# A change to a kernel

A Trainium2 kernel in Tile for eight cores. Each change is traced through the code before it is run; then its result is given, and at the end why.

## The inputs

From the reference program:

~~~python
D_MODEL = 1024
BATCH = 1
SEQ = 512
DEPTH = 1
CHUNK = 64
Q_BLOCK = 128
SB_HEADS = 8
SB_HEAD_DIM = 64
SB_WIDTH = SB_HEADS * SB_HEAD_DIM
RET_HEADS = 4
RET_KEY_DIM = 128
RET_VALUE_DIM = 128
RET_QK_WIDTH = RET_HEADS * RET_KEY_DIM
RET_V_WIDTH = RET_HEADS * RET_VALUE_DIM
D_FF = 4 * D_MODEL
RMS_EPS = 1e-6
GN_EPS = 1e-5
ROPE_BASE = 10000.0
SPLIT_SIZES = (SB_WIDTH, SB_WIDTH, SB_WIDTH,
               RET_QK_WIDTH, RET_QK_WIDTH, RET_V_WIDTH, RET_V_WIDTH,
               D_MODEL, D_MODEL)
SPLIT_POINTS = tuple(int(p) for p in np.cumsum(SPLIT_SIZES)[:-1])
W_IN_COLS = int(sum(SPLIT_SIZES))
kernel_name = "sandwich_macaron_stickbreak_retention_hybrid"
_drawn_inputs = setup_float32
def setup_float32(seed: int = 0) -> dict:
    key = jax.random.key(0)
    ks = jax.random.split(key, 20)
    def dense(k, fan_in, fan_out):
        return jax.random.normal(k, (DEPTH, fan_in, fan_out), jnp.float32) * fan_in ** -0.5
    def gain(k):
        return 1.0 + 0.02 * jax.random.normal(k, (DEPTH, D_MODEL), jnp.float32)
    return {
        "x": jax.random.normal(ks[0], (BATCH, SEQ, D_MODEL), jnp.float32),
        "g_ffn1_pre": gain(ks[1]),
        "g_ffn1_post": gain(ks[2]),
        "w_ffn1_gate": dense(ks[3], D_MODEL, D_FF),
        "w_ffn1_up": dense(ks[4], D_MODEL, D_FF),
        "w_ffn1_down": dense(ks[5], D_FF, D_MODEL),
        "g_mix_pre": gain(ks[6]),
        "w_in": dense(ks[7], D_MODEL, W_IN_COLS),
        "w_proj_sb": dense(ks[8], SB_WIDTH, D_MODEL),
        "w_proj_ret": dense(ks[9], RET_V_WIDTH, D_MODEL),
        "w_out": dense(ks[10], D_MODEL, D_MODEL),
        "g_mix_post": gain(ks[11]),
        "g_ffn2_pre": gain(ks[12]),
        "g_ffn2_post": gain(ks[13]),
        "w_ffn2_gate": dense(ks[14], D_MODEL, D_FF),
        "w_ffn2_up": dense(ks[15], D_MODEL, D_FF),
        "w_ffn2_down": dense(ks[16], D_FF, D_MODEL),
    }
def setup_float32(seed=0):
    import zlib
    import numpy as np
    out = dict(_drawn_inputs(seed))
    spreads = {}
    factors = {'g_ffn1_pre': 2.904,
     'g_ffn1_post': 4.391,
     'g_mix_post': 11.022,
     'g_ffn2_pre': 19.849,
     'g_ffn2_post': 33.831}
    for name, (base, spread) in spreads.items():
        noise = np.random.default_rng([zlib.crc32(name.encode()), seed]).standard_normal(out[name].shape)
        drawn = base * np.exp(spread * noise) if base else spread * noise
        out[name] = __import__('jax').numpy.asarray(drawn.astype(out[name].dtype))
    for name, factor in factors.items():
        out[name] = (out[name] * factor).astype(out[name].dtype)
    return out
def setup_inputs():
    return {k: jnp.asarray(v).astype(jnp.bfloat16) for k, v in setup_float32(0).items()}
~~~

## The kernel

This version passes the check below. Lines that stand in the diff are not repeated here, as marked.

~~~python
from contextlib import ExitStack
import ml_dtypes
import numpy as np
import concourse.bass as bass
from concourse import mybir
BF = mybir.dt.bfloat16
F32 = mybir.dt.float32
AF = mybir.ActivationFunctionType
OP = mybir.AluOpType
M8 = ("core_a", "core_b", "hbm")
GROUPS = [list(range(8))]
# ... lines 12 to 17 stand in the diff
    return {
        "w_ffn1_gate": col, "w_ffn1_up": col, "w_ffn1_down": row,
        "w_ffn2_gate": col, "w_ffn2_up": col, "w_ffn2_down": row,
        "w_proj_sb": col, "w_proj_ret": col, "w_out": row,
    }
def _tables():
    bf = ml_dtypes.bfloat16
    p = np.arange(128)
    ident = np.eye(128)
    rot = np.zeros((128, 128))
    rot[np.arange(64) + 64, np.arange(64)] = -1.0
    rot[np.arange(64), np.arange(64) + 64] = 1.0
    hide = np.where(p[None, :] >= p[:, None], -1e30, 0.0)
    sel = np.zeros((128, 2, 32))
    for q2 in range(2):
        sel[p, q2, q2 * 16 + p % 16] = 1.0
    small = np.concatenate([rot, hide, sel.reshape(128, -1)], 1)
    grp = (p[:, None] % 16 == p[None, :] % 16).astype(np.float32) / 1024.0
    pos = np.arange(512)
    inv = 10000.0 ** (-(np.arange(64) / 64.0))
    ang = inv[:, None] * pos[None, :]
    cos = np.concatenate([np.cos(ang)] * 2, 0)
    sin = np.concatenate([np.sin(ang)] * 2, 0)
    per = np.zeros((8, 128, 256 + NB * 384))
    for core in range(8):
        head, par = core // 2, core % 2
        lg = np.log(1.0 - 2.0 ** (-5.0 - head))
        c = np.arange(64)
        for w in range(4):
            d = (3 - w) * 128 + par * 64 + c[None, :] - p[:, None]
            per[core, :, w * 64:(w + 1) * 64] = np.where(d >= 0, np.exp(np.maximum(d, 0) * lg), 0.0)
        for t in range(NB):
            b = 256 + t * 384
            qp = t * 128 + par * 64 + c
            kp = t * 128 + p
            sc = 128.0 ** -0.5
            per[core, :, b:b + 192] = np.concatenate([cos[:, qp], cos[:, kp] * sc], 1)
            per[core, :, b + 192:b + 384] = np.concatenate([sin[:, qp], sin[:, kp] * sc], 1)
    return ident.astype(bf), small.astype(bf), grp, per.astype(bf)
def kernel(tc, ins, outs):
    nc = tc.nc
    ident_np, small_np, grp_np, per_np = _tables()
    ident_d = nc.inline_tensor(ident_np, name="kident")
    small_d = nc.inline_tensor(small_np, name="ksmall")
    grp_d = nc.inline_tensor(grp_np, name="kgrp")
    per_d = nc.inline_tensor(per_np, name="kper")
    pid = nc.sync.partition_id()
    par64 = (nc.vector.partition_id() % 2) * 64
    hd128 = (pid // 2) * 128
    sb64 = pid * 64
# ... lines 68 to 76 stand in the diff
            if after is not None:
                tc.add_manual_dep(
                    d.ins, after.ins.name,
                    mybir.DependencyInfo(mybir.DependencyClass.Sync, mybir.DependencyReason.DATA),
                    reason="keeps loads out of the exchanges' way")
            return d
        xt = [cst.tile([128, 1024], BF, name=f"xt{t}") for t in range(NB)]
        xrows = ins["x"][0].rearrange("(t p) d -> t p d", p=128)
        load(xt[0][:], xrows[0])
        ident_t = cst.tile([128, 128], BF, name="ident")
# ... lines 87 to 100 stand in the diff
        for t in range(NB):
            nc.gpsimd.memset(left[:, t, (t + 1) * 128:(t + 1) * 128 + 1], 1.0)
        def ffn_weights(i):
            wg = [cst.tile([128, 2, 512], BF, name=f"wg{i}_{c}") for c in range(4)]
            wu = [cst.tile([128, 2, 512], BF, name=f"wu{i}_{c}") for c in range(4)]
            wd = [cst.tile([128, 2, 1024], BF, name=f"wd{i}_{c}", tag=f"wd{c}") for c in range(2)]
            g = ins[f"w_ffn{i}_gate"][0].rearrange("(c k p) f -> c p k f", c=4, p=128)
            u = ins[f"w_ffn{i}_up"][0].rearrange("(c k p) f -> c p k f", c=4, p=128)
            d = ins[f"w_ffn{i}_down"][0].rearrange("(c k p) f -> c p k f", c=2, p=128)
            def gu(c, after=None):
                load(wg[c][:], g[c], after)
                load(wu[c][:], u[c])
            def down(c, after=None):
                load(wd[c][:], d[c], after)
            return (wg, wu, wd), gu, down
        W = {}
        W[1], gu1, down1 = ffn_weights(1)
        W[2], gu2, down2 = ffn_weights(2)
        for c in range(4):
            gu1(c)
        load(xt[2][:], xrows[2])
        for c in range(2):
            down1(c)
        load(xt[3][:], xrows[3])
        win = ins["w_in"][0].rearrange("(k p) f -> p k f", p=128)
        wsb = cst.tile([128, 8, 128], BF, name="wsb")
        wv = cst.tile([128, 8, 192], BF, name="wv")
        wqr = cst.tile([128, 8, 128], BF, name="wqr")
        wkr = cst.tile([128, 8, 128], BF, name="wkr")
        wgr = cst.tile([128, 8, 128], BF, name="wgr")
        wgt = cst.tile([128, 8, 2, 128], BF, name="wgt")
        per = cst.tile([128, per_np.shape[2]], BF, name="per")
        decay = per[:, 0:256].rearrange("p (w c) -> p w c", w=4)
        wps = cst.tile([128, 8, 128], BF, name="wps")
        wpr = cst.tile([128, 4, 128], BF, name="wpr")
        wo = cst.tile([128, 1024], BF, name="wo")
        small = cst.tile([128, small_np.shape[1]], BF, name="small")
        rot, hide = small[:, 0:128], small[:, 128:256]
        sel = small[:, 256:320].rearrange("p (q m) -> p q m", q=2)
        grp = cst.tile([128, 128], F32, name="grp")
        gpost = cst.tile([128, 3, 128], BF, name="gpost")
        xown = cst.tile([128, NB, 128], BF, name="xown")
        xv = ins["x"][0].rearrange("(t S s) (q c) -> S q s t c", t=NB, S=8, q=8)
        def own(*qs):
            for q in qs:
                load(xown[q * 16:(q + 1) * 16], xv[bass.ds(pid, 1), q].squeeze(0))
        load(wsb[:, :, 0:64], win[:, :, bass.ds(sb64, 64)])
        load(small[:], small_d[:, :])
        load(wsb[:, :, 64:128], win[:, :, bass.ds(sb64 + 512, 64)])
        load(grp[:], grp_d[:, :])
        for j, n in enumerate(("g_ffn1_post", "g_mix_post", "g_ffn2_post")):
            load(gpost[:, j, :], ins[n][0].rearrange("(q c) -> q c", q=8).unsqueeze(1).broadcast_to([8, 16, 128]))
        load(wkr[:], win[:, :, bass.ds(hd128 + 2048, 128)])
        own(0, 1, 2)
        load(wqr[:], win[:, :, bass.ds(hd128 + 1536, 128)])
        own(3, 4, 5)
        load(wv[:, :, 0:64], win[:, :, bass.ds(sb64 + 1024, 64)])
        own(6, 7)
        def loads_1(a):
            load(wv[:, :, 64:192], win[:, :, bass.ds(hd128 + 2560, 128)], a)
            load(per[:], per_d[bass.ds(pid, 1)].squeeze(0))
        def loads_2(a):
            load(wgr[:], win[:, :, bass.ds(hd128 + 3072, 128)], a)
        def loads_3(a):
            load(wgt[:, :, 0, :], win[:, :, bass.ds(pid * 128 + 3584, 128)], a)
            load(wgt[:, :, 1, :], win[:, :, bass.ds(pid * 128 + 4608, 128)])
        def loads_4(a):
            ps_v = ins["w_proj_sb"][0].rearrange("(r d) c -> d r c", d=64)
            load(wps[0:64], ps_v, a)
            load(wps[64:128], ps_v)
# ... lines 171 to 188 stand in the diff
        def exchange(src, view=lambda a: a, **kw):
            i = len(used)
            used.append(i)
# ... lines 192 to 517 stand in the diff
~~~

## The check

Each version is built for the chip and then run in the instruction-level simulator with its race detector on. The run must end, and the outputs must be finite and agree with the reference within bounds. A version can fail by a data race, a semaphore race, a deadlock, NaN or inf, wrong values, a read of memory that it has not written, or a refusal by the build. The simulator fills memory that was never written with NaN and refuses most reads of bytes that still belong to an earlier tile. Tile gives a tile its slot at its first write; tiles of one tag take their slots in the order in which the code first writes them, while other ready work may be reordered; a deadlock over slots is found when the kernel is built.

## Change 1, to the kernel above

~~~diff
--- before.py
+++ after.py
@@ -12,6 +12,17 @@
 RMS_EPS = 1e-6
 GN_EPS = 1e-5
 NB = 4
+ORDER = (
+    "nrm.0 nrm.1 pt.0 pt.0 h.0 pt.1 pt.1 h.0 h.0 h.0 h.1 h.0 h.0 h.1 h.0 nrm.2 h.0 h.1 h.1 h.1 nrm.3 "
+    "gains.0 h.1 pt.2 h.1 d.0 h.1 e.0 pt.3 pt.3 d.1 pt.2 e.1 h.2 h.3 h.2 h.2 h.2 h.3 s.0 h.2 h.2 r.0 h.2 "
+    "h.3 s.1 h.2 L1.0 h.3 q.0 h.3 r.1 h.3 h.3 h.3 p.0 d.2 e.2 q.1 L2.0 d.3 e.3 p.1 pq.0 L3.0 L4.0 L5.0 "
+    "L6.0 L7.0 L8.0 L9.0 L10.0 L11.0 s.2 z.0 r.2 pv.0 kq.0 s.3 pq.1 q.2 wt.0 r.3 pp.0 z.1 pr.0 kq.1 pv.1 "
+    "q.3 rs.0 pr.1 wt.1 ga.0 ga.1 gb.1 pp.1 gb.0 p.2 r2.0 p.3 rs.1 r2.1 po.0 po.1 pq.2 pq.3 gb.3 z.2 kq.2 "
+    "z.3 kq.3 pv.3 pr.2 pv.2 pr.3 gb.2 pp.3 pm.1 wt.2 ga.2 pp.2 ga.3 wt.3 pm.0 po2.1 rs.3 rs.2 po2.0 r2.3 "
+    "r2.2 s.1 r.1 po.3 s.0 po.2 r.0 q.1 pm.3 p.1 pm.2 q.0 po2.3 po2.2 p.0 h.1 h.1 h.1 h.1 h.1 h.1 s.2 h.1 "
+    "h.1 r.2 h.0 h.0 h.0 h.0 h.0 q.2 h.0 s.3 h.0 h.0 r.3 p.2 d.1 e.1 d.0 q.3 e.0 h.2 h.2 p.3 h.2 h.2 h.2 "
+    "h.2 h.2 s.0 h.2 h.3 h.3 fin.0 s.1 h.3 h.3 h.3 d.2 e.2 fin.1 h.3 h.3 h.3 d.3 s.2 e.3 fin.2 s.3 fin.3"
+).split()
 def input_shard_spec():
     col = (None, None, M8)
     row = (None, M8, None)
@@ -68,9 +79,9 @@
     with ExitStack() as es:
         cst = es.enter_context(tc.sbuf_pool(name="cst", bufs=1))
         wk = es.enter_context(tc.sbuf_pool(name="wk", bufs=2))
-        psA = es.enter_context(tc.psum_pool(name="psA", bufs=4))
-        psD = es.enter_context(tc.psum_pool(name="psD", bufs=2))
-        psS = es.enter_context(tc.psum_pool(name="psS", bufs=2))
+        ps = es.enter_context(tc.psum_pool(name="ps", bufs=8))
+        def bank(shape, dt=F32):
+            return ps.tile(shape, dt, name="bank", tag="bank")
         es.enter_context(tc.manual_schedule(engines={mybir.EngineType.PE, mybir.EngineType.SP}))
         def load(out, in_, after=None):
             d = nc.sync.dma_start(out=out, in_=in_)
@@ -87,14 +98,14 @@
         load(ident_t[:], ident_d[:, :])
         ident = ident_t[:]
         load(xt[1][:], xrows[1])
-        gr = cst.tile([24, 128], BF, name="gr")
-        for j, n in enumerate(("g_ffn1_pre", "g_mix_pre", "g_ffn2_pre")):
-            nc.scalar.dma_start(out=gr[j * 8:(j + 1) * 8, :], in_=ins[n][0].rearrange("(k p) -> k p", p=128))
         heat = cst.tile([128, 128], BF, name="heat")
         nc.vector.memset(heat[:], 0.0)
         warm = cst.tile([128, 1], F32, name="warm")
         nc.vector.memset(warm[:], 0.0)
         nc.scalar.activation(warm[:], warm[:], AF.Sigmoid)
+        gr = cst.tile([24, 128], BF, name="gr")
+        for j, n in enumerate(("g_ffn1_pre", "g_mix_pre", "g_ffn2_pre")):
+            nc.scalar.dma_start(out=gr[j * 8:(j + 1) * 8, :], in_=ins[n][0].rearrange("(k p) -> k p", p=128))
         nh = cst.tile([128, 1], F32, name="nh")
         nc.gpsimd.memset(nh[:], -0.5)
         left = cst.tile([128, NB, 513], F32, name="left")
@@ -171,18 +182,19 @@
         def loads_5(a):
             load(wpr[:], ins["w_proj_ret"][0].rearrange("(r d) c -> d r c", d=128), a)
             load(wo[:], ins["w_out"][0])
-        dummy = psS.tile([128, 512], F32, name="dummy", tag="S")
+        pe = []
+        def mm(*a, **k):
+            pe[:] = [nc.tensor.matmul(*a, **k)]
+        def tr(*a):
+            pe[:] = [nc.tensor.transpose(*a)]
+        dummy = bank([128, 512])
         for _ in range(34):
-            nc.tensor.matmul(dummy[:, 0:128], lhsT=heat[:], rhs=heat[:], start=True, stop=True)
-        gps = psS.tile([128, 24], BF, name="gps", tag="S")
-        nc.tensor.transpose(gps[:], gr[:], ident[0:24, 0:24])
+            mm(dummy[:, 0:128], lhsT=heat[:], rhs=heat[:], start=True, stop=True)
+        gps = bank([128, 24], BF)
+        tr(gps[:], gr[:], ident[0:24, 0:24])
         gpre = cst.tile([128, 3, 8], F32, name="gpre")
         nc.scalar.copy(gpre[:], gps[:].rearrange("p (j k) -> p j k", j=3))
         gph = cst.tile([128, 3, 128], F32, name="gph")
-        def rstd_of(ms):
-            r = wk.tile([128, 1], F32, name="rstd", tag="rstd", bufs=4)
-            nc.gpsimd.tensor_tensor(r[0:ms.shape[0]], ms, nh[0:ms.shape[0]], OP.pow)
-            return r
         land = [cst.tile([128, 1024], BF, name=f"land{i}") for i in range(7 * NB)]
         cc = es.enter_context(tc.collective(replica_groups=GROUPS, shared_outs=[a[:] for a in land], sems=7 * NB))
         used = []
@@ -192,326 +204,318 @@
             inc = cc.remote_dma_broadcast_einops(view(land[i][:]), src, remote_sem=cc.sems[i], **kw)
             cc.wait_inc(cc.sems[i], inc, acquire=[view(land[i][:])])
             return view(land[i][:])
-        MM = 0.066
-        def first_norm(t, box):
-            ss = wk.tile([128, 2], F32, name="ss2", tag="ss2", bufs=4)
-            junk = wk.tile([128, 1024], BF, name="junk", tag="junk")
-            nc.scalar.activation(junk[:, 0:512], xt[t][:, 0:512], AF.Square, accum_out=ss[:, 0:1])
-            nc.vector.scalar_tensor_tensor(junk[:, 512:], xt[t][:, 512:], 1.0, xt[t][:, 512:], OP.mult, OP.mult,
-                                           accum_out=ss[:, 1:2])
-            ms = wk.tile([128, 1], F32, name="ms", tag="ms", bufs=4)
-            me = wk.tile([128, 1], F32, name="me", tag="me", bufs=4)
-            nc.vector.tensor_scalar(me[:], ss[:, 1:2], 1.0 / 1024, RMS_EPS, OP.mult, OP.add)
-            nc.vector.scalar_tensor_tensor(ms[:], ss[:, 0:1], 1.0 / 1024, me[:], OP.mult, OP.add)
-            r = rstd_of(ms[:])
-            hTs = []
-            for h in range(2):
-                hb = wk.tile([128, 512], BF, name="hb", tag="hb", bufs=4)
-                nc.vector.tensor_scalar(hb[:], xt[t][:, h * 512:(h + 1) * 512], r[:], None, OP.mult)
-                pt = psD.tile([128, 4, 128], BF, name="pt", tag="D")
+        def tmp(name, shape, dt=F32, bufs=2):
+            return wk.tile(shape, dt, name=name, tag=name, bufs=bufs)
+        def rstd_of(ms):
+            r = tmp("rstd", [128, 1], bufs=4)
+            nc.gpsimd.tensor_tensor(r[0:ms.shape[0]], ms, nh[0:ms.shape[0]], OP.pow)
+            return r
+        ksall = cst.tile([64, 512], BF, name="ksall")
+        krall = cst.tile([128, 512], BF, name="krall")
+        vall = cst.tile([128, NB, 192], BF, name="vall")
+        def mean_square(t, split):
+            ss = tmp("ss2", [128, 2], bufs=4)
+            junk = tmp("junk", [128, 1024], BF, bufs=1)
+            ms = tmp("ms", [128, 1], bufs=4)
+            if split:
+                nc.scalar.activation(junk[:, 0:512], xt[t][:, 0:512], AF.Square, accum_out=ss[:, 0:1])
+                nc.vector.scalar_tensor_tensor(junk[:, 512:], xt[t][:, 512:], 1.0, xt[t][:, 512:], OP.mult, OP.mult,
+                                               accum_out=ss[:, 1:2])
+                me = tmp("me", [128, 1], bufs=4)
+                nc.vector.tensor_scalar(me[:], ss[:, 1:2], 1.0 / 1024, RMS_EPS, OP.mult, OP.add)
+                nc.vector.scalar_tensor_tensor(ms[:], ss[:, 0:1], 1.0 / 1024, me[:], OP.mult, OP.add)
+            else:
+                nc.scalar.activation(junk[:], xt[t][:], AF.Square, accum_out=ss[:, 0:1])
+                nc.vector.tensor_scalar(ms[:], ss[:, 0:1], 1.0 / 1024, RMS_EPS, OP.mult, OP.add)
+            return ms
+        class Block:
+            def __init__(self, t):
+                self.t = t
+            def nrm(self):
+                t = self.t
+                r = rstd_of(mean_square(t, t == 0)[:])
+                self.hb = []
+                for h in range(2):
+                    hb = tmp("hb", [128, 512], BF, bufs=4)
+                    nc.vector.tensor_scalar(hb[:], xt[t][:, h * 512:(h + 1) * 512], r[:], None, OP.mult)
+                    self.hb.append(hb)
+                self.hT = []
+            def pt(self):
+                h = len(self.hT)
+                pt = bank([128, 4, 128], BF)
                 for k in range(4):
-                    nc.tensor.transpose(pt[:, k, :], hb[:, k * 128:(k + 1) * 128], ident)
+                    tr(pt[:, k, :], self.hb[h][:, k * 128:(k + 1) * 128], ident)
                 hT = wk.tile([128, 4, 128], BF, name="hT1", tag=f"hT1_{h}", bufs=3)
                 g = gpre[:, 0, 4 * h:4 * h + 4].unsqueeze(2)
                 nc.vector.tensor_tensor(hT[:], pt[:], g.broadcast_to([128, 4, 128]), OP.mult)
-                hTs.append(hT)
-            box.append(lambda k: hTs[k // 4][:, k % 4, :])
-            yield 8 * MM, 1.0
-        def ffn(i, rhs, box, outer_k=False):
-            wg, wu, wd = W[i]
-            act = wk.tile([128, 4, 128], BF, name="act", tag="act")
-            def mm(ps, m, j, k):
-                w = (wg, wu)[j][k // 2]
-                nc.tensor.matmul(ps[:, m % 2, j, :], lhsT=w[:, k % 2, m * 128:(m + 1) * 128], rhs=rhs(k),
-                                 start=(k == 0 and (not outer_k or (m % 2 == 0 and j == 0))), stop=(k == 7),
-                                 skip_group_check=outer_k)
-            def evac(ps, b):
-                sg = wk.tile([128, 2, 128], BF, name="sg", tag="sg")
-                nc.scalar.activation(sg[:], ps[:, :, 0, :], AF.Sigmoid)
-                sw = wk.tile([128, 2, 128], F32, name="sw", tag="sw")
-                nc.vector.tensor_tensor(sw[:], sg[:], ps[:, :, 0, :], OP.mult)
-                nc.vector.tensor_tensor(act[:, 2 * b:2 * b + 2, :], sw[:], ps[:, :, 1, :], OP.mult)
-            def gu_tile():
-                return psA.tile([128, 2, 2, 128], F32, name="gu", tag="A")
-            if outer_k:
-                ps = [gu_tile(), gu_tile()]
-                for c in range(4):
-                    for m in range(4):
+                self.hT.append(hT)
+                self.rhs = lambda k: self.hT[k // 4][:, k % 4, :]
+                self.ffn = 1
+                self.step = 0
+            def mm(self, gu, m, j, k, outer):
+                w = W[self.ffn][j][k // 2]
+                mm(gu[:, m % 2, j, :], lhsT=w[:, k % 2, m * 128:(m + 1) * 128], rhs=self.rhs(k),
+                                 start=(k == 0 and (not outer or (m % 2 == 0 and j == 0))), stop=(k == 7),
+                                 skip_group_check=outer)
+            def evac(self, gu):
+                sg = tmp("sg", [128, 2, 128], BF)
+                nc.scalar.activation(sg[:], gu[:, :, 0, :], AF.Sigmoid)
+                sw = tmp("sw", [128, 2, 128])
+                nc.vector.tensor_tensor(sw[:], sg[:], gu[:, :, 0, :], OP.mult)
+                act = tmp("act", [128, 2, 128], BF, bufs=6)
+                nc.vector.tensor_tensor(act[:], sw[:], gu[:, :, 1, :], OP.mult)
+                self.act.append(act)
+            def h(self):
+                i, self.step = self.step, self.step + 1
+                if i == 0:
+                    self.act, self.gu = [], []
+                if self.ffn == 1 and self.t < 2:
+                    c, b = divmod(i, 2)
+                    if c == 0:
+                        self.gu.append(bank([128, 2, 2, 128]))
+                    for m in (2 * b, 2 * b + 1):
                         for j in range(2):
                             for k in (2 * c, 2 * c + 1):
-                                mm(ps[m // 2], m, j, k)
-                        if c == 3 and m % 2:
-                            evac(ps[m // 2], m // 2)
-                    yield 16 * MM, (1.1 if c == 3 else 1.6 - 16 * MM)
-            else:
-                for b in range(2):
-                    ps1 = gu_tile()
-                    for m in (2 * b, 2 * b + 1):
-                        for j in range(2):
-                            for k in range(8):
-                                mm(ps1, m, j, k)
-                        if m % 2:
-                            evac(ps1, b)
-                        yield 16 * MM, (1.1 if m == 3 else 0)
-            src = wk.tile([128, 1024], BF, name="src", tag="src")
-            for n in range(2):
-                pd = psD.tile([128, 512], F32, name="pd", tag="D")
+                                self.mm(self.gu[b], m, j, k, True)
+                    if c == 3:
+                        self.evac(self.gu[b])
+                else:
+                    m, j = divmod(i, 2)
+                    if i % 4 == 0:
+                        self.gu.append(bank([128, 2, 2, 128]))
+                    for k in range(8):
+                        self.mm(self.gu[-1], m, j, k, False)
+                    if i % 4 == 3:
+                        self.evac(self.gu[-1])
+            def drain(self, n, pd):
+                if n == 0:
+                    self.src = tmp("src", [128, 1024], BF)
+                    nc.scalar.copy(self.src[:, 0:512], pd[:])
+                else:
+                    nc.vector.tensor_copy(self.src[:, 512:], pd[:])
+                    self.rcv = exchange(self.src[:], rearrange="R (S s) f -> S (R s) f")
+            def down(self, n):
+                pd = bank([128, 512])
                 for k in range(4):
-                    nc.tensor.matmul(pd[:], lhsT=act[:, k, :], rhs=wd[k // 2][:, k % 2, n * 512:(n + 1) * 512],
+                    mm(pd[:], lhsT=self.act[k // 2][:, k % 2, :],
+                                     rhs=W[self.ffn][2][k // 2][:, k % 2, n * 512:(n + 1) * 512],
                                      start=(k == 0), stop=(k == 3))
-                drain(src[:, n * 512:(n + 1) * 512], pd, n)
-                if n == 1:
-                    box.append(a2a(src))
-                yield 16 * MM, (3.2 if n else 0)
-        def drain(dst, pd, n):
-            if n == 0:
-                nc.scalar.copy(dst, pd[:])
-            else:
-                nc.vector.tensor_copy(dst, pd[:])
-        def a2a(src):
-            return exchange(src[:], rearrange="R (S s) f -> S (R s) f")
-        def stat(src, pcol, eps):
-            junk = wk.tile([128, 128], BF, name="junk2", tag="junk2")
-            ss = wk.tile([128, 1], F32, name="ss", tag="ss", bufs=4)
-            nc.scalar.activation(junk[:], src, AF.Square, accum_out=ss[:])
-            nc.tensor.matmul(pcol, lhsT=grp[:], rhs=ss[:], start=True, stop=True)
-            ms = wk.tile([128, 1], F32, name="ms", tag="ms", bufs=4)
-            nc.vector.tensor_scalar(ms[:], pcol, eps, None, OP.add)
-            return rstd_of(ms[:])
-        def residual(rcv, j, eps, xprev, odt, box, hook=None):
-            ps = psS.tile([128, 512], F32, name="sum", tag="S")
-            for q2 in range(2):
-                for g in range(4):
-                    q = 2 * g + q2
-                    last = nc.tensor.matmul(ps[32 * g:32 * g + 32, 0:128], lhsT=sel[:, q2, :],
-                                            rhs=rcv[:, q * 128:(q + 1) * 128], start=(q2 == 0), stop=(q2 == 1),
-                                            tile_position=(0, 32 * g))
-            if hook:
-                hook(last)
-            yield 4 * MM, 0.6
-            r = stat(ps[:, 0:128], ps[:, 128:129], eps)
-            t1 = wk.tile([128, 128], F32, name="t1", tag="t1")
-            nc.vector.scalar_tensor_tensor(t1[:], ps[:, 0:128], r[:], gph[:, j, :], OP.mult, OP.mult)
-            xn = wk.tile([128, 128], odt, name="xn", tag=f"xn{j}", bufs=4)
-            nc.vector.tensor_tensor(xn[:], t1[:], xprev, OP.add)
-            box.append(xn)
-            yield MM, 2.0
-        def to_all(xn, j, box, hook=None):
-            ps = psS.tile([128, 512], F32, name="st2", tag="S")
-            r = stat(xn[:], ps[:, 0:1], RMS_EPS)
-            hb = wk.tile([128, 128], BF, name="hb2", tag="hb2")
-            nc.vector.tensor_scalar(hb[:], xn[:], r[:], None, OP.mult)
-            yield MM, 1.1
-            pt = psS.tile([128, 8, 16], BF, name="pt2", tag="S")
-            nc.tensor.transpose(pt[:].rearrange("p k r -> p (k r)"), hb[:], ident)
-            mine = wk.tile([128, 8, 16], BF, name="mine", tag="mine")
-            last = nc.vector.tensor_tensor(mine[:], pt[:], gpre[:, j, :].unsqueeze(2).broadcast_to([128, 8, 16]),
-                                           OP.mult)
-            every = exchange(mine[:], view=lambda a: a.rearrange("p (R k r) -> p R k r", R=8, k=8),
-                             repeat="R p k r -> S p R k r")
-            if hook:
-                hook(last)
-            box.append(every)
-            yield MM, 2.8
-        ksall = cst.tile([64, 512], BF, name="ksall")
-        krall = cst.tile([128, 512], BF, name="krall")
-        vall = cst.tile([128, NB, 192], BF, name="vall")
-        projected = set()
-        def project(t, every, S):
-            rhs = lambda k: every[:, :, k, :]
-            hs = wk.tile([128, 8, 128], BF, name="hs", tag="hs")
-            nc.vector.tensor_copy(hs[:].rearrange("p k (R s) -> p R k s", R=8), every[:])
-            hq = wk.tile([128, 8, 64], BF, name="hq", tag="hq")
-            nc.vector.tensor_copy(hq[:], hs[:, :, bass.ds(par64, 64)])
-            pq = psA.tile([128, 128], F32, name="pq", tag="A")
-            for k in range(8):
-                nc.tensor.matmul(pq[:], lhsT=wsb[:, k, :], rhs=rhs(k), start=(k == 0), stop=(k == 7))
-            S["qs"] = qs = wk.tile([64, 128], BF, name="qs", tag="qs")
-            nc.scalar.mul(qs[:], pq[0:64, :], 0.125)
-            nc.vector.tensor_copy(ksall[:, t * 128:(t + 1) * 128], pq[64:128, :])
-            yield 8 * MM, 0
-            pqk = psA.tile([128, 192], F32, name="pqk", tag="A")
-            for k in range(8):
-                nc.tensor.matmul(pqk[:, 64:192], lhsT=wkr[:, k, :], rhs=rhs(k), start=(k == 0), stop=(k == 7))
-            for k in range(8):
-                nc.tensor.matmul(pqk[:, 0:64], lhsT=wqr[:, k, :], rhs=hq[:, k, :], start=(k == 0), stop=(k == 7))
-            raw = wk.tile([128, 192], BF, name="raw", tag="raw")
-            nc.scalar.copy(raw[:], pqk[:])
-            b = 256 + t * 384
-            c1 = wk.tile([128, 192], F32, name="c1", tag="c1")
-            nc.vector.tensor_tensor(c1[:], pqk[:], per[:, b:b + 192], OP.mult)
-            yield 12 * MM, 0
-            pv = psA.tile([128, 192], F32, name="pv", tag="A")
-            for k in range(8):
-                nc.tensor.matmul(pv[:], lhsT=hs[:, k, :], rhs=wv[:, k, :], start=(k == 0), stop=(k == 7))
-            nc.scalar.copy(vall[:, t, :], pv[:])
-            pp = psA.tile([128, 192], F32, name="pp", tag="A")
-            nc.tensor.matmul(pp[:], lhsT=rot, rhs=raw[:], start=True, stop=True)
-            c2 = wk.tile([128, 192], F32, name="c2", tag="c2")
-            nc.vector.tensor_tensor(c2[:], pp[:], per[:, b + 192:b + 384], OP.mult)
-            S["qr"] = qr = wk.tile([128, 64], BF, name="qr", tag="qr")
-            nc.vector.tensor_tensor(qr[:], c1[:, 0:64], c2[:, 0:64], OP.add)
-            nc.vector.tensor_tensor(krall[:, t * 128:(t + 1) * 128], c1[:, 64:192], c2[:, 64:192], OP.add)
-            projected.add(t)
-            yield 14 * MM, 0
-            pr = psA.tile([64, 128], F32, name="pr", tag="A")
-            for k in range(8):
-                nc.tensor.matmul(pr[:], lhsT=hq[:, k, :], rhs=wgr[:, k, :], start=(k == 0), stop=(k == 7))
-            tg = wk.tile([64, 128], F32, name="tg", tag="tg")
-            nc.scalar.activation(tg[:], pr[:], AF.Sigmoid)
-            S["sg"] = sgr = wk.tile([64, 128], F32, name="sgr", tag="sgr")
-            nc.vector.tensor_tensor(sgr[:], tg[:], pr[:], OP.mult)
-            yield 8 * MM, 0.3
-        def gates(t, every, S):
-            pg = psA.tile([128, 2, 128], F32, name="pg", tag="A")
-            for j in range(2):
+                self.drain(n, pd)
+            def d(self):
+                self.down(0)
+            def e(self):
+                self.down(1)
+            def stat(self, src, pcol):
+                junk = tmp("junk2", [128, 128], BF)
+                ss = tmp("ss", [128, 1], bufs=4)
+                nc.scalar.activation(junk[:], src, AF.Square, accum_out=ss[:])
+                self.ss, self.pcol = ss, pcol
+            def rstd(self):
+                mm(self.pcol, lhsT=grp[:], rhs=self.ss[:], start=True, stop=True)
+                ms = tmp("ms", [128, 1], bufs=4)
+                nc.vector.tensor_scalar(ms[:], self.pcol, RMS_EPS, None, OP.add)
+                return rstd_of(ms[:])
+            def s(self):
+                self.sum = bank([128, 512])
+                for q2 in range(2):
+                    for g in range(4):
+                        q = 2 * g + q2
+                        mm(self.sum[32 * g:32 * g + 32, 0:128], lhsT=sel[:, q2, :],
+                                         rhs=self.rcv[:, q * 128:(q + 1) * 128], start=(q2 == 0), stop=(q2 == 1),
+                                         tile_position=(0, 32 * g))
+                self.stat(self.sum[:, 0:128], self.sum[:, 128:129])
+            def residual(self, j, odt):
+                r = self.rstd()
+                t1 = tmp("t1", [128, 128])
+                nc.vector.scalar_tensor_tensor(t1[:], self.sum[:, 0:128], r[:], gph[:, j, :], OP.mult, OP.mult)
+                xn = tmp(f"xn{self.t}", [128, 128], odt)
+                nc.vector.tensor_tensor(xn[:], t1[:], xown[:, self.t, :] if j == 0 else self.x[:], OP.add)
+                self.x = xn
+            def r(self):
+                self.residual(self.stage, F32)
+                self.st = bank([128, 1])
+                self.stat(self.x[:], self.st[:])
+            def q(self):
+                r = self.rstd()
+                self.hx = tmp("hb2", [128, 128], BF)
+                nc.vector.tensor_scalar(self.hx[:], self.x[:], r[:], None, OP.mult)
+            def p(self):
+                pt = bank([128, 8, 16], BF)
+                tr(pt[:].rearrange("p k r -> p (k r)"), self.hx[:], ident)
+                mine = tmp("mine", [128, 8, 16], BF)
+                g = gpre[:, self.stage + 1, :].unsqueeze(2)
+                nc.vector.tensor_tensor(mine[:], pt[:], g.broadcast_to([128, 8, 16]), OP.mult)
+                self.every = exchange(mine[:], view=lambda a: a.rearrange("p (R k r) -> p R k r", R=8, k=8),
+                                      repeat="R p k r -> S p R k r")
+                every = self.every
+                self.rhs = lambda k: every[:, :, k, :]
+                self.stage += 1
+                self.ffn = 2
+                self.step = 0
+            def fin(self):
+                self.residual(2, BF)
+                t = self.t
+                xall = exchange(self.x[:], view=lambda a: a.rearrange("p (q c) -> p q c", q=8),
+                                repeat="R (q s) c -> S (R s) q c", sizes={"s": 16})
+                nc.sync.dma_start(out=outs[0][0, t * 128:(t + 1) * 128, :], in_=xall.rearrange("p q c -> p (q c)"))
+            def pq(self):
+                t = self.t
+                self.hs = tmp("hs", [128, 8, 128], BF)
+                nc.vector.tensor_copy(self.hs[:].rearrange("p k (R s) -> p R k s", R=8), self.every)
+                self.hq = tmp("hq", [128, 8, 64], BF)
+                nc.vector.tensor_copy(self.hq[:], self.hs[:, :, bass.ds(par64, 64)])
+                pq = bank([128, 128])
                 for k in range(8):
-                    nc.tensor.matmul(pg[:, j, :], lhsT=wgt[:, k, j, :], rhs=every[:, :, k, :],
-                                     start=(k == 0), stop=(k == 7))
-            S["gate"] = gate = wk.tile([128, 2, 128], F32, name="gate", tag="gate", bufs=3)
-            nc.scalar.activation(gate[:], pg[:], AF.Sigmoid)
-            yield 16 * MM, 0.4
-        def attend(t, every, S):
-            n = (t + 1) * 128
-            z = psA.tile([128, 512], F32, name="z", tag="A")
-            nc.tensor.matmul(z[:, 0:n], lhsT=S["qs"][:], rhs=ksall[:, 0:n], start=True, stop=False,
-                             skip_group_check=True)
-            nc.tensor.matmul(z[:, n - 128:n], lhsT=ident, rhs=hide, start=False, stop=True, skip_group_check=True)
-            keep = wk.tile([128, 512], F32, name="keep", tag="keep")
-            nc.scalar.activation(keep[:, 0:n], z[:, 0:n], AF.Sigmoid, scale=-1.0)
-            take = wk.tile([128, 512], BF, name="take", tag="take")
-            nc.scalar.activation(take[:, 0:n], z[:, 0:n], AF.Sigmoid)
-            lf = left[:, t, :]
-            nc.vector.tensor_tensor_scan(lf[:, 0:n][:, ::-1], keep[:, 0:n][:, ::-1], keep[:, 0:n][:, ::-1],
-                                         1.0, OP.mult, OP.bypass)
-            w = wk.tile([128, 512], BF, name="w", tag="w")
-            nc.vector.tensor_tensor(w[:, 0:n], take[:, 0:n], lf[:, 1:n + 1], OP.mult)
-            prs = psA.tile([128, t + 1, 64], F32, name="prs", tag="A")
-            for i in range(t + 1):
-                nc.tensor.matmul(prs[:, i, :], lhsT=krall[:, i * 128:(i + 1) * 128], rhs=S["qr"][:],
-                                 start=True, stop=True)
-            sd = wk.tile([128, t + 1, 64], BF, name="sd", tag="sd")
-            nc.vector.tensor_tensor(sd[:], prs[:], decay[:, 3 - t:4, :], OP.mult)
-            yield (1.5 * t + 2.5) * MM, 0
-            yield from gates(t, every, S)
-            pr2 = psD.tile([64, 128], F32, name="pr2", tag="D")
-            for i in range(t + 1):
-                nc.tensor.matmul(pr2[:], lhsT=sd[:, i, :], rhs=vall[:, i, 64:192], start=(i == 0), stop=(i == t))
-            st = wk.tile([64, 6], F32, name="bn", tag="bn")
-            nc.vector.bn_stats(st[:], pr2[:])
-            mv = wk.tile([64, 2], F32, name="mv", tag="mv")
-            nc.vector.bn_aggr(mv[:], st[:])
-            ve = wk.tile([64, 1], F32, name="ve", tag="ve")
-            nc.vector.tensor_scalar(ve[:], mv[:, 1:2], GN_EPS, None, OP.add)
-            r = rstd_of(ve[:])
-            on = wk.tile([64, 128], F32, name="on", tag="on")
-            nc.vector.tensor_scalar(on[:], pr2[:], mv[:, 0:1], r[0:64], OP.subtract, OP.mult)
-            orow = wk.tile([64, 128], BF, name="orow", tag="orow")
-            nc.vector.tensor_tensor(orow[:], on[:], S["sg"][:], OP.mult)
-            yield (t + 1) * MM, 1.0 + 0.6 * t
-            wt = psS.tile([128, 4, 128], BF, name="wt", tag="S")
-            for i in range(t + 1):
-                nc.tensor.transpose(wt[:, i, :], w[:, i * 128:(i + 1) * 128], ident)
-            wT = wk.tile([128, 4, 128], BF, name="wT", tag="wT")
-            nc.scalar.copy(wT[:, 0:t + 1, :], wt[:, 0:t + 1, :])
-            yield (t + 1) * MM, 0.6
-            om = wk.tile([128, 128], BF, name="om", tag="om")
-            po = psD.tile([128, 64], F32, name="po", tag="D")
-            for i in range(t + 1):
+                    mm(pq[:], lhsT=wsb[:, k, :], rhs=self.rhs(k), start=(k == 0), stop=(k == 7))
+                self.qs = tmp("qs", [64, 128], BF, bufs=4)
+                nc.scalar.mul(self.qs[:], pq[0:64, :], 0.125)
+                nc.vector.tensor_copy(ksall[:, t * 128:(t + 1) * 128], pq[64:128, :])
+            def kq(self):
+                pqk = bank([128, 192])
+                for k in range(8):
+                    mm(pqk[:, 64:192], lhsT=wkr[:, k, :], rhs=self.rhs(k), start=(k == 0), stop=(k == 7))
+                for k in range(8):
+                    mm(pqk[:, 0:64], lhsT=wqr[:, k, :], rhs=self.hq[:, k, :], start=(k == 0),
+                                     stop=(k == 7))
+                self.raw = tmp("raw", [128, 192], BF)
+                nc.scalar.copy(self.raw[:], pqk[:])
+                b = 256 + self.t * 384
+                self.c1 = tmp("c1", [128, 192])
+                nc.vector.tensor_tensor(self.c1[:], pqk[:], per[:, b:b + 192], OP.mult)
+            def pv(self):
+                pv = bank([128, 192])
+                for k in range(8):
+                    mm(pv[:], lhsT=self.hs[:, k, :], rhs=wv[:, k, :], start=(k == 0), stop=(k == 7))
+                nc.scalar.copy(vall[:, self.t, :], pv[:])
+            def pp(self):
+                t = self.t
+                pp = bank([128, 192])
+                mm(pp[:], lhsT=rot, rhs=self.raw[:], start=True, stop=True)
+                c2 = tmp("c2", [128, 192])
+                b = 256 + t * 384
+                nc.vector.tensor_tensor(c2[:], pp[:], per[:, b + 192:b + 384], OP.mult)
+                self.qr = tmp("qr", [128, 64], BF, bufs=4)
+                nc.vector.tensor_tensor(self.qr[:], self.c1[:, 0:64], c2[:, 0:64], OP.add)
+                nc.vector.tensor_tensor(krall[:, t * 128:(t + 1) * 128], self.c1[:, 64:192], c2[:, 64:192], OP.add)
+            def pr(self):
+                pr = bank([64, 128])
+                for k in range(8):
+                    mm(pr[:], lhsT=self.hq[:, k, :], rhs=wgr[:, k, :], start=(k == 0), stop=(k == 7))
+                tg = tmp("tg", [64, 128])
+                nc.scalar.activation(tg[:], pr[:], AF.Sigmoid)
+                self.sg = tmp("sgr", [64, 128], bufs=4)
+                nc.vector.tensor_tensor(self.sg[:], tg[:], pr[:], OP.mult)
+            def gate(self, j):
+                pg = bank([128, 128])
+                for k in range(8):
+                    mm(pg[:], lhsT=wgt[:, k, j, :], rhs=self.every[:, :, k, :], start=(k == 0),
+                                     stop=(k == 7))
+                gate = tmp(f"gate{j}", [128, 128], bufs=4)
+                nc.scalar.activation(gate[:], pg[:], AF.Sigmoid)
+                return gate
+            def ga(self):
+                self.g0 = self.gate(0)
+            def gb(self):
+                self.g1 = self.gate(1)
+            def z(self):
+                t = self.t
+                n = (t + 1) * 128
+                z = bank([128, 512])
+                mm(z[:, 0:n], lhsT=self.qs[:], rhs=ksall[:, 0:n], start=True, stop=False,
+                                 skip_group_check=True)
+                mm(z[:, n - 128:n], lhsT=ident, rhs=hide, start=False, stop=True, skip_group_check=True)
+                keep = tmp("keep", [128, 512])
+                nc.scalar.activation(keep[:, 0:n], z[:, 0:n], AF.Sigmoid, scale=-1.0)
+                take = tmp("take", [128, 512], BF)
+                nc.scalar.activation(take[:, 0:n], z[:, 0:n], AF.Sigmoid)
+                lf = left[:, t, :]
+                nc.vector.tensor_tensor_scan(lf[:, 0:n][:, ::-1], keep[:, 0:n][:, ::-1], keep[:, 0:n][:, ::-1],
+                                             1.0, OP.mult, OP.bypass)
+                self.w = tmp("w", [128, 512], BF)
+                nc.vector.tensor_tensor(self.w[:, 0:n], take[:, 0:n], lf[:, 1:n + 1], OP.mult)
+            def wt(self):
+                t = self.t
+                wt = bank([128, 4, 128], BF)
+                for i in range(t + 1):
+                    tr(wt[:, i, :], self.w[:, i * 128:(i + 1) * 128], ident)
+                self.wT = tmp("wT", [128, 4, 128], BF)
+                nc.scalar.copy(self.wT[:, 0:t + 1, :], wt[:, 0:t + 1, :])
+            def rs(self):
+                t = self.t
+                prs = bank([128, t + 1, 64])
+                for i in range(t + 1):
+                    mm(prs[:, i, :], lhsT=krall[:, i * 128:(i + 1) * 128], rhs=self.qr[:],
+                                     start=True, stop=True)
+                self.sd = tmp("sd", [128, 4, 64], BF)
+                nc.vector.tensor_tensor(self.sd[:, 0:t + 1], prs[:], decay[:, 3 - t:4, :], OP.mult)
+            def r2(self):
+                t = self.t
+                pr2 = bank([64, 128])
+                for i in range(t + 1):
+                    mm(pr2[:], lhsT=self.sd[:, i, :], rhs=vall[:, i, 64:192], start=(i == 0), stop=(i == t))
+                st = tmp("bn", [64, 6])
+                nc.vector.bn_stats(st[:], pr2[:])
+                mv = tmp("mv", [64, 2])
+                nc.vector.bn_aggr(mv[:], st[:])
+                ve = tmp("ve", [64, 1])
+                nc.vector.tensor_scalar(ve[:], mv[:, 1:2], GN_EPS, None, OP.add)
+                r = rstd_of(ve[:])
+                on = tmp("on", [64, 128])
+                nc.vector.tensor_scalar(on[:], pr2[:], mv[:, 0:1], r[0:64], OP.subtract, OP.mult)
+                self.orow = tmp("orow", [64, 128], BF)
+                nc.vector.tensor_tensor(self.orow[:], on[:], self.sg[:], OP.mult)
+            def po(self):
+                t = self.t
+                om = tmp("om", [128, 128], BF)
+                po = bank([128, 64])
+                for i in range(t + 1):
+                    for u in range(2):
+                        mm(po[u * 64:(u + 1) * 64, :], lhsT=vall[:, i, 0:64],
+                                         rhs=self.wT[:, i, u * 64:(u + 1) * 64], start=(i == 0), stop=(i == t),
+                                         tile_position=(0, u * 64))
+                nc.scalar.copy(om[:, 0:64], po[:])
+                pt = bank([128, 64], BF)
+                tr(pt[:], self.orow[:], ident[0:64, 0:64])
+                nc.vector.tensor_copy(om[:, 64:128], pt[:])
+                self.oall = exchange(om[:], view=lambda a: a.rearrange("p (R f) -> p R f", R=8),
+                                     repeat="R p f -> S p R f")
+            def pm(self):
+                oall = self.oall
+                pm = [bank([128, 64]) for _ in range(2)]
+                for r in range(8):
+                    for u in range(2):
+                        mm(pm[u][:], lhsT=wps[u * 64:(u + 1) * 64, r, :],
+                                         rhs=oall[u * 64:(u + 1) * 64, r, 0:64], start=(r == 0), stop=(r == 7),
+                                         tile_position=(u * 64, 0))
+                pr = bank([128, 128])
+                for d in range(4):
+                    mm(pr[:], lhsT=wpr[:, d, :], rhs=oall[:, 2 * d:2 * d + 2, 64:128],
+                                     start=(d == 0), stop=(d == 3))
+                mg = tmp("mg", [128, 2, 128])
                 for u in range(2):
-                    nc.tensor.matmul(po[u * 64:(u + 1) * 64, :], lhsT=vall[:, i, 0:64],
-                                     rhs=wT[:, i, u * 64:(u + 1) * 64], start=(i == 0), stop=(i == t),
-                                     tile_position=(0, u * 64))
-            nc.scalar.copy(om[:, 0:64], po[:])
-            pt = psS.tile([128, 64], BF, name="pto", tag="S")
-            nc.tensor.transpose(pt[:], orow[:], ident[0:64, 0:64])
-            nc.vector.tensor_copy(om[:, 64:128], pt[:])
-            S["oall"] = exchange(om[:], view=lambda a: a.rearrange("p (R f) -> p R f", R=8),
-                                 repeat="R p f -> S p R f")
-            yield (t + 2) * MM, 3.0
-        def merge(S, box):
-            oall = S["oall"]
-            pm = [psA.tile([128, 256], F32, name="pm", tag="A") for _ in range(2)]
-            for r in range(8):
-                for u in range(2):
-                    nc.tensor.matmul(pm[u][:, 0:64], lhsT=wps[u * 64:(u + 1) * 64, r, :],
-                                     rhs=oall[u * 64:(u + 1) * 64, r, 0:64], start=(r == 0), stop=(r == 7),
-                                     tile_position=(u * 64, 0))
-            pr = psA.tile([128, 128], F32, name="pmr", tag="A")
-            for d in range(4):
-                nc.tensor.matmul(pr[:], lhsT=wpr[:, d, :], rhs=oall[:, 2 * d:2 * d + 2, 64:128],
-                                 start=(d == 0), stop=(d == 3))
-            mg = wk.tile([128, 2, 128], F32, name="mg", tag="mg")
-            gate = S["gate"]
-            for u in range(2):
-                nc.vector.tensor_tensor(mg[:, 0, u * 64:(u + 1) * 64], gate[:, 0, u * 64:(u + 1) * 64],
-                                        pm[u][:, 0:64], OP.mult)
-            nc.vector.tensor_tensor(mg[:, 1, :], gate[:, 1, :], pr[:], OP.mult)
-            m = wk.tile([128, 128], BF, name="m", tag="m")
-            nc.vector.tensor_tensor(m[:], mg[:, 0, :], mg[:, 1, :], OP.add)
-            yield 8 * MM, 1.0
-            src = wk.tile([128, 1024], BF, name="src", tag="src")
-            for n in range(2):
-                pd = psD.tile([128, 512], F32, name="pd", tag="D")
-                nc.tensor.matmul(pd[:], lhsT=m[:], rhs=wo[:, n * 512:(n + 1) * 512], start=True, stop=True)
-                drain(src[:, n * 512:(n + 1) * 512], pd, n)
-            box.append(a2a(src))
-            yield 8 * MM, 3.2
-        def finish(t, x3):
-            xall = exchange(x3[:], view=lambda a: a.rearrange("p (q c) -> p q c", q=8),
-                            repeat="R (q s) c -> S (R s) q c", sizes={"s": 16})
-            nc.sync.dma_start(out=outs[0][0, t * 128:(t + 1) * 128, :], in_=xall.rearrange("p q c -> p (q c)"))
-        def gu_at(c):
-            return lambda a: gu2(c, a)
-        def down_at(c):
-            return lambda a: down2(c, a)
-        hooks = {(0, 0): loads_1, (0, 1): loads_2, (1, 0): loads_3, (1, 1): loads_4, (2, 0): loads_5,
-                 (2, 1): gu_at(0), (3, 0): gu_at(1), (3, 1): gu_at(2), (0, 2): gu_at(3), (1, 2): down_at(0),
-                 (0, 3): down_at(1)}
-        stage = [0] * NB
-        tiny = [False] * NB
-        def block(t):
-            b, r, x, e, S = [], [], [], [], {}
-            yield from first_norm(t, b)
-            yield from ffn(1, b[0], r, outer_k=(t < 2))
-            stage[t] = 1
-            tiny[t] = True
-            yield from residual(r[0], 0, RMS_EPS, xown[:, t, :], F32, x, hooks.get((t, 0)))
-            yield from to_all(x[0], 1, e, hooks.get((t, 1)))
-            tiny[t] = False
-            yield from project(t, e[0], S)
-            while t and (t - 1) not in projected:
-                yield 0, 0.3
-            yield from attend(t, e[0], S)
-            stage[t] = 2
-            yield from merge(S, r)
-            stage[t] = 3
-            tiny[t] = True
-            yield from residual(r[1], 1, RMS_EPS, x[0][:], F32, x, hooks.get((t, 2)))
-            yield from to_all(x[1], 2, e, hooks.get((t, 3)))
-            tiny[t] = False
-            yield from ffn(2, lambda k: e[1][:, :, k, :], r)
-            tiny[t] = True
-            yield from residual(r[2], 2, RMS_EPS, x[1][:], BF, x)
-            finish(t, x[2])
-        gens = [block(t) for t in range(NB)]
-        ready = [0.0, 0.5, 9.0, 9.0]
-        now = 0.0
-        scaled = False
-        live = set(range(NB))
-        while live:
-            can = [t for t in live if ready[t] <= now + 0.05]
-            if can:
-                t = min(can, key=lambda t: (not tiny[t], stage[t], t))
-            else:
-                t = min(live, key=lambda t: (ready[t], t))
-            got = next(gens[t], None)
-            if got is None:
-                live.remove(t)
-                continue
-            if not scaled:
-                scaled = True
+                    nc.vector.tensor_tensor(mg[:, 0, u * 64:(u + 1) * 64], self.g0[:, u * 64:(u + 1) * 64],
+                                            pm[u][:], OP.mult)
+                nc.vector.tensor_tensor(mg[:, 1, :], self.g1[:], pr[:], OP.mult)
+                self.m = tmp("m", [128, 128], BF)
+                nc.vector.tensor_tensor(self.m[:], mg[:, 0, :], mg[:, 1, :], OP.add)
+            def po2(self):
+                for n in range(2):
+                    pd = bank([128, 512])
+                    mm(pd[:], lhsT=self.m[:], rhs=wo[:, n * 512:(n + 1) * 512], start=True, stop=True)
+                    self.drain(n, pd)
+            stage = 0
+        loads = {
+            "L1": loads_1, "L2": loads_2, "L3": loads_3, "L4": loads_4, "L5": loads_5,
+            "L6": lambda a: gu2(0, a), "L7": lambda a: gu2(1, a), "L8": lambda a: gu2(2, a),
+            "L9": lambda a: gu2(3, a), "L10": lambda a: down2(0, a), "L11": lambda a: down2(1, a),
+        }
+        blocks = [Block(t) for t in range(NB)]
+        for item in ORDER:
+            name, t = item.split(".")
+            if name in loads:
+                loads[name](pe[-1])
+            elif name == "gains":
                 for j, f in ((0, 0.5), (1, 1.0), (2, 0.5)):
                     nc.gpsimd.tensor_scalar(gph[:, j, :], gpost[:, j, :], f, None, OP.mult)
-            now = max(now, ready[t]) + got[0]
-            ready[t] = now + got[1]
+            else:
+                getattr(blocks[int(t)], name)()
~~~

### Trace

1. Hunks, in order.
   - `ORDER` is a new string giving the PE and SP program order.
   - `psA` (4), `psD` (2) and `psS` (2) become one PSUM pool with `bufs=8` and tag `bank`.
   - The `gr` loads on the Act queue move behind the `warm` activation.
   - `mm` and `tr` record the last PE instruction in `pe`; `dummy` and `gps` use `bank`.
   - The generators become `Block` methods driven by `ORDER`. `act` becomes 6 half tiles, `junk` 1 slot, `xn{t}` 2 slots, `qs`, `qr` and `sgr` 4 slots, and the gates two tags of 4. Load hooks become L1 to L11.

2. Do the counts in `ORDER` fit the state machines?
   - The first `h.0` run is 1+3+2+1+1 = 8, `h.1` is 8, `h.2` is 1+3+2+1+1 = 8, and `h.3` is 8.
   - The second runs are `h.1` 6+2, `h.0` 5+1+2, `h.2` 2+5+1 and `h.3` 2+3+3, all 8.
   - For t<2 in ffn 1, `c, b = divmod(i, 2)` opens banks at i=0 and 1 and evacuates at 6 and 7. Otherwise banks open at i=0 and 4 and are evacuated at 3 and 7.
   - `self.step` is zeroed by `pt` and by `p`, each before its run. No instance attribute shares a method's name, and `mm(...)` inside a method resolves to the enclosing function, since class scope is not searched.

3. Is the accumulation still right? In the outer form only m even, j=0, k=0 starts. The Trainium skill's PSUM page states that the first matmul's flag clears the whole bank's bits, so the other three groups overwrite at k=0 and add later. In the inner form each group finishes its 8 k before the next start. `pcol` starts in the bank of `sum`, after `sum` has finished; only bits clear, and the data stays for `t1`. Nothing is lost.

4. Is every value written before its reader under that name?
   - `stage` goes 0, 1, 2 through two `p` calls, giving `gpre` rows 1 and 2 and `gph` rows 0, 1, 2. `gains.0` precedes `r.0`.
   - `z.2` and `z.3` follow `pq.2 pq.3`. `rs.3` follows `pp.3` and `pp.2`. `r2.3` and `po.3` follow `pv.3` and `pv.2`. `rs.1` follows `pp.0` and `pp.1`.
   - `pm.1` and `pm.0` follow their `po` and both gates; so do `pm.3` and `pm.2`.
   - Each second `s.t` follows `po2.t`, and each third follows the second `e.t`.
   - L1 precedes `pv.0` and `kq.0`, L2 precedes `pr.0`, L3 precedes `ga.0`, L4 and L5 precede `pm.1`, and L6 to L11 precede the second `h.1`.
   - Exchanges number `e`, `p`, `po`, `po2`, `p`, `e`, `fin` = 7 per block, 28 in all, matching `land`.

5. Can SBUF slots lock the fixed PE order?
   - `hs`: `pq.0`, `pv.0`, `pq.1`, `pv.1`, then `pq.2 pq.3 … pv.3 … pv.2`; at most 2.
   - `hq`: `pr.0` and `pr.1` precede `pq.2`; at most 2. `raw` and `c1`: `kq.2 kq.3` then `pp.3 pp.2`; 2.
   - `w`: `z.2 z.3` then `wt.2 wt.3`; 2. `wT`: `wt.2`, `wt.3`, then `po.3`, `po.2`; 2. `sd`: `rs.3 rs.2 r2.3 r2.2`; 2. `orow` and `m` likewise 2.
   - `hb2`: `q.2`, `q.3`, `p.2`, `p.3`; 2. `ss` never exceeds 2 of 4.
   - `act`: at most two blocks, 4 of 6. `hT1_0` has 3 slots; block 3 takes block 0's, whose last `h.0` lies earlier.
   - `xn{t}`: `fin` needs a third tile, and the first was last read in the second `r`.
   - `wd` has one slot per tag. L10 follows `e.3`, the last ffn 1 reader of both chunks, so that wait ends.

6. Can the eight PSUM slots lock? Banks that must outlive a PE item are `gu` and `sum`. Early on, blocks 0 and 1 hold four `gu` banks while `pt.2` takes one more; with evacuations pending there are still slots that free without a later PE item. In the second part `gu` of blocks 2 and 3 and one `sum` make three. `st` is requested in `r`, but its first write is the matmul in `q`, where it is read at once, so it holds nothing between. `pm` takes two banks, then `pr` a third; their readers need gates computed earlier. No evacuation waits on a later PE item.

7. Could row tiles collide? `pm[0]` and `pm[1]` lie at row tiles 0 and 64 but are separate `bank` tiles, each padded to its own bank. `po` and `sum` use column tiles of disjoint quadrants. `bank` is at most 512 fp32, 2 KiB, and 8 × 2 KiB fills the 16 KiB exactly.

8. SP order: L1 waits on an `h.2` matmul, L2 on that of `q.1`, and L3 and later on `pq.0`, each traced earlier. Whatever feeds `pq.0` (`p.0`'s exchange) is traced before L3. Which queue carries the remote sends is not shown.

9. SBUF bytes per partition.
   - `cst`: `land` 57344, `xt` 8192, gate/up weights 32768, `wd` 8192, `left` 8224 padded, projection weights 2048+3072+6144+4096+2048+1024+2048 = 20480. Then `per` 3584, `small`, `grp`, `gpost` and `xown` 2944, `ident`, `gr` and `heat` 768, `gph` 1536, `ksall`, `krall` and `vall` 3584. Sum 147616.
   - `wk` large tiles: `hb` 4096, `hT1` 6144, `src` 4096, `junk` 2048, `keep` 4096, `take`, `w` and `wT` 6144, `sd` 1024, `sw` and `sg` 3072, `act` 3072, `xn` 4096, `hs` and `hq` 6144, `c1`, `c2` and `raw` 3840, gates 4096, `sgr`, `tg` and `on` 4096, `orow` and `om` 1024, `mg` 2048, `m`, `mine`, `hb2` and `junk2` 2048, `t1` 1024, `qs` 1024, `qr` 512. Sum 63744.
   - Total 212352, against about 208 KiB; a few hundred bytes remain. The change adds 512+256+1024+1024+1024 and removes 2048+1024, net 768.
   - The Trainium skill gives the limit only as roughly 208 KiB, so this margin is thin but positive.

10. Neighbours and operands: `gr` still precedes the `gps` transpose, and its DMA behind the sigmoid only starts later. New operands such as `self.sd[:, 0:t + 1]` against `decay[:, 3 - t:4, :]` agree in shape (t+1, 64). GpSimd's work in the changed lines, `gph` and the `pow`, touches only SBUF; `ms` and `ve`, which the `pow` reads, are SBUF tiles. The 0.3 µs yields that were dropped carried no waits; the one in the `projected` loop kept a reader's code behind its writer's, which `ORDER` now does, and Tile's own dependencies then order the readers.

11. Weighing: no read lacks its writer, and no slot cycle was found. The riskiest new access is the shared `bank` pool under a fixed PE order, closed by `sum` and `gu` being the only cross-item holders; the tight SBUF total comes second. The forecast is a pass, with a remaining chance of a space refusal or slot deadlock.

Verdict before the run: it passes the check (chance of passing: 86 in 100).

### Result

The version passed the check.

## Why change 1 passed

A near version deadlocked:

~~~text
concourse.bass_interp.DeadlockException: Deadlock detected!
Tile xn_1539 (needed by I-1540, InstTensorTensor from kernel.py::332) is waiting for a slot of tag 'xn' (without tag= or offset=, a tile's tag is its name) of pool 'wk' (bufs=4); all of that tag's slots are held by xn_655, xn_742, xn_889, xn_972.
If the tiles on a line above must be live at the same time, raise bufs= for their tag or give some of them another tag.
Core 0, ins I-1544, InstActivation from kernel.py::311 deadlocked waiting for instruction I-1540, InstTensorTensor from kernel.py::332 to complete in instruction I-1544
[cut]
~~~

From that version to this one:

~~~diff
--- before.py
+++ after.py
@@ -216,5 +216,5 @@
         def mean_square(t, split):
             ss = tmp("ss2", [128, 2], bufs=4)
-            junk = tmp("junk", [128, 1024], BF)
+            junk = tmp("junk", [128, 1024], BF, bufs=1)
             ms = tmp("ms", [128, 1], bufs=4)
             if split:
@@ -263,5 +263,5 @@
                 sw = tmp("sw", [128, 2, 128])
                 nc.vector.tensor_tensor(sw[:], sg[:], gu[:, :, 0, :], OP.mult)
-                act = tmp("act", [128, 2, 128], BF, bufs=4)
+                act = tmp("act", [128, 2, 128], BF, bufs=6)
                 nc.vector.tensor_tensor(act[:], sw[:], gu[:, :, 1, :], OP.mult)
                 self.act.append(act)
@@ -329,5 +329,5 @@
                 t1 = tmp("t1", [128, 128])
                 nc.vector.scalar_tensor_tensor(t1[:], self.sum[:, 0:128], r[:], gph[:, j, :], OP.mult, OP.mult)
-                xn = tmp("xn", [128, 128], odt, bufs=4)
+                xn = tmp(f"xn{self.t}", [128, 128], odt)
                 nc.vector.tensor_tensor(xn[:], t1[:], xown[:, self.t, :] if j == 0 else self.x[:], OP.add)
                 self.x = xn
~~~

The easiest place to break is the residual tile. `residual` writes a new `xn` while reading `self.x[:]` as its previous value, so a block's old tile cannot be released until the instruction that needs the new slot has run. `ORDER` runs all four first `r.t` items before the first second-stage one, `s.1 r.1`, so four tiles are live by then.

The near version gave every block one tag, `tmp("xn", [128, 128], odt, bufs=4)`. Its message says `xn_1539`, needed by `I-1540`, `InstTensorTensor`, finds all slots held by `xn_655, xn_742, xn_889, xn_972`. Only `residual` writes `xn`, and its add is line 332 in the last hunk above, so by `ORDER` these are the four first residuals and the waiting add is that of the second `r.1`. The activation `I-1544` at line 311, the square in `stat`, waits behind it. The add must free one of the four but cannot start.

`tmp(f"xn{self.t}", [128, 128], odt)` gives each block two slots: one for the tile being read and one for the tile being written. `fin` takes the slot that the second `r` released. The kernel before the change was protected by `tag=f"xn{j}"` with `bufs=4`, a set of four per stage.

The deciding rule, that a tile waits for a free slot of its tag, is in the message. The release order comes from the code.

On a chip. No chip run of this version is shown, and a pass in the simulator leaves that open.

The trace in hindsight. The forecast was right. Step 5 decided it: "`fin` needs a third tile, and the first was last read in the second `r`" is exactly the two-slot condition per block, although step 11 ranked the shared PSUM pool as riskier. The space sum recounts to 147616 + 63744 + 992 = 212352 bytes, and the net growth to 768. The result settles the doubts about a space refusal and a slot cycle. Step 8 left the queue of the remote sends open because no printed line names it, and step 9 rested on an approximate limit.

To carry over. When a new issue order interleaves blocks that share a pool tag, count the tiles live at each instruction that reads a block's old tile while writing its new one. The tag needs one slot more than the most tiles live just before any of them, or the tiles need separate tags: one per block with two slots each, or one per stage with a slot for each block, as before the change.
